# A change to a kernel

A Trainium2 kernel in raw Bass. Each change is traced through the code before it is run; then its result is given, and at the end why.

## The inputs

From the reference program:

~~~python
D_MODEL = 1024
BATCH = 1
SEQ = 1024
DEPTH = 1
DEC_BATCH = 8
DEC_SEQ = 8
PAST_LEN = 1024
PAGE_SIZE = 128
HEAD_DIM = 64
NSA_HEADS = 8
NSA_KV_HEADS = 2
NSA_GROUP = NSA_HEADS // NSA_KV_HEADS
NSA_W = NSA_HEADS * HEAD_DIM
NSA_KV_W = NSA_KV_HEADS * HEAD_DIM
CMP_LEN = 32
CMP_STRIDE = 16
CMP_HID = 128
SLC_BLOCK = 64
SLC_TOPK = 16
WINDOW = 512
RET_HEADS = 4
RET_W = RET_HEADS * HEAD_DIM
RET_CHUNK = 64
MEM_HEADS = 4
MEM_W = MEM_HEADS * HEAD_DIM
N_MEM = 256
MIX_W = NSA_W + RET_W + MEM_W
IN_SIZES = (NSA_W, 2 * NSA_KV_W, 2 * NSA_KV_W, 2 * NSA_KV_W, 3 * NSA_HEADS, NSA_W, RET_W, RET_W, RET_W, RET_W, MEM_W, MEM_W)
IN_W = 2 * NSA_W + 6 * NSA_KV_W + 3 * NSA_HEADS + 4 * RET_W + 2 * MEM_W
Q_BLOCK = 128
ROPE_BASE = 10000.0
EPS = 1e-6
NEG_INF = -1e30
SCALE = HEAD_DIM ** -0.5
kernel_name = 'hymba_nsa_retention_decoder_step'
_drawn_inputs = setup_inputs
def setup_inputs(seed: int = 0) -> dict:
    key = jax.random.key(seed)
    ks = jax.random.split(key, 24)
    f32 = jnp.float32
    nrm = lambda k, s, sc: jax.random.normal(k, s, f32) * sc
    n_pages = PAST_LEN // PAGE_SIZE
    n_used = DEC_BATCH * n_pages
    n_pool = n_used + n_used // 4
    wb = min(WINDOW, PAST_LEN)
    page_table = jax.random.permutation(ks[8], n_pool)[:n_used].reshape(DEC_BATCH, n_pages).astype(jnp.int32)
    return {
        'x_prompt': nrm(ks[0], (BATCH, SEQ, D_MODEL), 1.0),
        'mem_prompt': nrm(ks[1], (BATCH, N_MEM, D_MODEL), 1.0),
        'x_sample': nrm(ks[2], (DEC_BATCH, DEC_SEQ, D_MODEL), 1.0),
        'cache_nsa_cmp': nrm(ks[3], (DEPTH, n_pool, PAGE_SIZE, 2, NSA_KV_HEADS, HEAD_DIM), 1.0),
        'cache_nsa_slc': nrm(ks[4], (DEPTH, n_pool, PAGE_SIZE, 2, NSA_KV_HEADS, HEAD_DIM), 1.0),
        'cache_nsa_win': nrm(ks[5], (DEPTH, DEC_BATCH, wb, 2, NSA_KV_HEADS, HEAD_DIM), 1.0),
        'state_ret': nrm(ks[6], (DEPTH, DEC_BATCH, RET_HEADS, HEAD_DIM, HEAD_DIM), 1.0),
        'cache_mem': nrm(ks[7], (DEPTH, DEC_BATCH, N_MEM, 2, MEM_HEADS, HEAD_DIM), 1.0),
        'page_table': page_table,
        'ln_mix': 1.0 + nrm(ks[9], (DEPTH, D_MODEL), 0.05),
        'w_in': nrm(ks[10], (DEPTH, D_MODEL, IN_W), D_MODEL ** -0.5),
        'cmp_pe': nrm(ks[11], (DEPTH, 2, CMP_LEN, HEAD_DIM), 0.1),
        'cmp_w1': nrm(ks[12], (DEPTH, 2, CMP_LEN * HEAD_DIM, CMP_HID), (CMP_LEN * HEAD_DIM) ** -0.5),
        'cmp_b1': nrm(ks[13], (DEPTH, 2, CMP_HID), 0.02),
        'cmp_w2': nrm(ks[14], (DEPTH, 2, CMP_HID, HEAD_DIM), CMP_HID ** -0.5),
        'ret_gn': 1.0 + nrm(ks[15], (DEPTH, RET_W), 0.05),
        'ln_mem': 1.0 + nrm(ks[16], (DEPTH, D_MODEL), 0.05),
        'w_mem_kv': nrm(ks[17], (DEPTH, D_MODEL, 2 * MEM_W), D_MODEL ** -0.5),
        'w_out': nrm(ks[18], (DEPTH, MIX_W, D_MODEL), MIX_W ** -0.5),
        'ln_final': 1.0 + nrm(ks[19], (D_MODEL,), 0.05),
    }
def setup_inputs(seed=0):
    import zlib
    import numpy as np
    out = dict(_drawn_inputs(seed))
    spreads = {}
    factors = {'cache_nsa_cmp': 2.764,
     'cache_nsa_slc': 4.878,
     'cmp_pe': 5.637,
     'cmp_b1': 8.0,
     'ret_gn': 4.299,
     'cache_mem': 3.24}
    for name, (base, spread) in spreads.items():
        noise = np.random.default_rng([zlib.crc32(name.encode()), seed]).standard_normal(out[name].shape)
        drawn = base * np.exp(spread * noise) if base else spread * noise
        out[name] = jnp.asarray(drawn.astype(out[name].dtype))
    for name, factor in factors.items():
        out[name] = (out[name] * factor).astype(out[name].dtype)
    return out
~~~

## The kernel

This version passes the check below. Parts that the changes do not touch are left out, as marked.

~~~python
import numpy as np
import concourse.bass as bass
from concourse import mybir
F32 = mybir.dt.float32
F32R = mybir.dt.float32r
BF16 = mybir.dt.bfloat16
I32 = mybir.dt.int32
ALU = mybir.AluOpType
ACT = mybir.ActivationFunctionType
AX = mybir.AxisListType
D = 1024
T = 1024
NDB, DS = 8, 8
NS_TOK = NDB * DS
PAST, PAGE, NPOOL = 1024, 128, 80
NPG = PAST // PAGE
HD = 64
QT = T // 128
NT = QT + 1
NM = 256
WIN = 512
INW = 3352
KT = D // 128
SCALE = HD ** -0.5
EPS = 1e-6
# ... lines 26 to 32 stand in the diff
    return NS_TOK if n == QT else 128
def tile_col(n):
    return 128 * n if n <= QT else T + NS_TOK + 128 * (n - NT)
def constants():
# ... lines 37 to 46 left out
    rb, rs = r // 64, r % 8
    new = []
    for p in range(4):
        j = np.arange(64)
        new.append(np.where((j[None, :] // 8 == 2 * p + rb[:, None]) & (j[None, :] % 8 <= rs[:, None]), 0.0, NEG))
    winh = np.where(np.arange(8)[None, :] <= rs[:, None], NEG, 0.0)
    c["c_mask"] = np.concatenate([causal, tail] + cmpm + new + [winh], axis=1).astype(f)
    half = HD // 2
# ... lines 55 to 61 left out
    dd = np.concatenate([dq, dk], axis=1)
    c["c_rope"] = np.concatenate([(dd[:, :, None] * cs[:, None, :]).reshape(-1, 256), (dd[:, :, None] * sn[:, None, :]).reshape(-1, 256)], axis=1).astype(f)
    m_le_n = (q <= k).astype(f)
    same_b = (q // 8 == k // 8).astype(f)
    c["c_ret"] = np.concatenate([m_le_n, (m_le_n * same_b), (q // 64 == k // 64).astype(f)], axis=1).astype(f)
# ... lines 67 to 71 left out
    c["c_col"] = np.stack(dec + selkv + selh + selb + [rs], axis=1).astype(f)
    c["c_sum"] = ((r[:, None] // 32 == r[None, :] // 32) & (rs[:, None] == rs[None, :])).astype(f)
# ... lines 74 to 86 left out
class Link:
    def __init__(self, eng, sem):
        self.eng, self.sem, self.n = eng, sem, 0
    def do(self, ins):
        self.n += 1
        ins.then_inc(self.sem, 1)
    def wait(self):
        self.eng.wait_ge(self.sem, self.n)
    def step(self, ins):
        self.do(ins)
        self.wait()
def build(nc, io):
# ... lines 99 to 101 left out
    def S(name):
        if name not in sem:
            sem[name] = nc.alloc_semaphore(name)
        return sem[name]
    hD = nc.dram_tensor("h_scratch", [T + NS_TOK, INW], F32, kind="Internal").ap()
    oD = nc.dram_tensor("o_scratch", [NDB * 64, 3 * HD], F32, kind="Internal").ap()
# ... lines 108 to 117 left out
    new_mem = io["new_mem"][0, 0].rearrange("m a h d -> m (a h d)")
# ... lines 119 to 123 left out
    ident = fix("ident", [128, 128])
# ... lines 125 to 130 left out
    OC = fix("OC", [128, NT, 256])
    oc_end = fix.at
    small = fix("small", [128, 160])
# ... lines 134 to 137 left out
    HST = 4
# ... lines 139 to 184 left out
    rsq = rg("rsq", [128, 256])
# ... lines 186 to 191 left out
    gnb = rg("gnb", [128, 256])
# ... lines 193 to 208 left out
    P = [rp(f"P{i}", [128, T]) for i in range(2)]
# ... lines 210 to 231 left out
    VM = rp("VM", [128, 2, 256])
# ... lines 233 to 241 left out
    SG = ru("SG", [128, 2, NPG, 256])
    MK = nc.alloc_sbuf_tensor_at("s_MK", [128, 4, 2, 512], F32, offset=sg_at)
    wg_at = ru.at
    WG = ru("WG", [128, 2, 4, 256])
# ... lines 246 to 254 left out
    PC = ru("PC", [128, 64])
    pw_at = ru.at
    PW = ru("PW", [128, WIN + 64])
# ... lines 258 to 264 left out
    qs = rq("qs", [NS_TOK, 4, 2, HD])
# ... lines 266 to 271 left out
    OMs = ru("OMs", [128, 2, HD])
    OSp = [ru(f"OSp{i}", [128, 3, HD]) for i in range(2)]
# ... lines 274 to 280 left out
    on_s = ru("on_s", [NS_TOK, 8, 3, HD])
    om_s = ru("om_s", [NS_TOK, 4, HD])
# ... lines 283 to 302 left out
    UNITS = [(i, l) for i, g in BLOCKS for l in (range(4 * g, 4 * g + 4) if g < 4 else (16, 17))]
    NV = len(UNITS)
# ... lines 305 to 319 left out
    sm_before = [sum(per_unit(l) for _, l in UNITS[:v]) for v in range(NV)]
    D_ORDER = [QT] + sorted(range(QT), key=lambda i: of_tile[i][-1])
    NITEM = NDB // 2 + 1
# ... lines 323 to 331 stand in the diff
        return 128 * (t // 4), 256 * (t % 4)
    def trunk():
        jobs, steps, late = [], [], []
# ... lines 335 to 341 left out
        steps.extend([("x", 0), ("split_a", ("w", 0)), ("hl", 0), ("split_b", ("w", 0))])
        jobs.append((0, 0))
        late.append(0)
        steps.extend([("job_a", 0), ("x", 1), ("job_b", 0), ("ss", 0), ("hl", 1), ("ss", 1)])
        for n in range(2, NT + 2):
            steps.append(("x", n))
            steps.append(("hl", n))
            if n == 2:
                steps.extend([("split_a", ("w", 1)), ("split_b", ("w", 1))])
# ... lines 351 to 354 left out
            steps.extend([("rs", n - 2), ("ss", n)])
            if n == 6:
                steps.extend([("split_a", ("c", 0)), ("split_b", ("c", 0))])
# ... lines 358 to 369 left out
        steps.extend([("rs", NT), ("rs", NT + 1)])
# ... lines 371 to 384 left out
        groups += [[("r_fin", 0), ("r_s_out", 0), ("load_k", 0)], [], [], [], [], [("ktr", 0), ("ktr", 1)], [("ktr", 2), ("ktr", 3)], [("ktr", 4), ("maskb", 0)], [("qtr", 0), ("qtr", 1)], [("qtr", 2)]]
        fill = []
        for j in range(2, NCH):
            tiles = (NT, NT + 1) if j in MEM_CHUNKS else range(NT)
            for i, t in enumerate(tiles):
                if j + 1 < NCH and i == (0 if j in MEM_CHUNKS else 4):
                    steps.append(("split_a", ("w", j + 1)))
                if j + 1 < NCH and i == (1 if j in MEM_CHUNKS else 5):
# ... lines 393 to 396 left out
                if groups:
                    group = groups.pop(0)
                    steps.extend(group)
# ... lines 400 to 405 stand in the diff
    proj_jobs, b_steps = trunk()
    ring = [e for what, e in b_steps if what == "split_b"]
    ring_at = {e: 2 * k for k, e in enumerate(ring)}
    def by_act(j):
        return j in ACT_CHUNKS
    def evac_count(q, act):
        return sum(by_act(j) == act for j, _ in proj_jobs[:q + 1])
    def wait_evac(eng, q):
        act = by_act(proj_jobs[q][0])
        eng.wait_ge(S("h_evac_act") if act else S("h_evac_dve"), evac_count(q, act))
    last_job, first_job = {}, {}
    for q, (j, t) in enumerate(proj_jobs):
        last_job[j] = q
        first_job.setdefault(j, q)
    def wait_stored(eng, q):
        for i in range(HST):
            eng.wait_ge(S(f"h_out{i}"), 16 * len(range(i, q + 1, HST)))
# ... lines 423 to 445 left out
    def split_hi(act, e, halves):
        for half in halves:
            m = ring_at[e] + half
            act.wait_ge(S(f"w_in{half}"), 16 * (m // 2 + 1))
            if half == 0 and e[0] == "w" and e[1] >= 2:
                act.wait_ge(S("h_mm"), last_job[e[1] - 2] + 1)
# ... lines 452 to 454 left out
            if e[0] == "w":
                for k in range(4):
                    nc.scalar.activation(hi[:, k], raw[:, k], ACT.Copy, scale=split_gain(e, 4 * half + k)).then_inc(S("w_hi"), 1)
            else:
                nc.scalar.copy(hi, raw).then_inc(S("w_hi"), 1)
    def split_lo(dve, e, halves):
        for half in halves:
# ... lines 462 to 464 left out
            if e[0] == "w":
                for k in range(4):
                    dve.wait_ge(S("w_hi"), before + k + 1)
                    ins = nc.vector.scalar_tensor_tensor(out=lo[:, k], in0=raw[:, k], scalar=split_gain(e, 4 * half + k), in1=hi[:, k].bitcast(F32), op0=ALU.mult, op1=ALU.subtract)
# ... lines 469 to 485 left out
        ch, cl = tile_col(t) + (NS_TOK if t > QT else 0), tile_col(t) - (NS_TOK if t > QT else 0)
# ... lines 487 to 495 left out
    def x_split(n, g, dst):
        at = tile_col(n) + (NS_TOK if n > QT and dst is xhi or n == QT and dst is xlo else -NS_TOK if n > QT else 0)
        return (xhi if n == QT else dst)[:, 4 * g:4 * g + 4, at:at + tile_rows(n)]
    def sp_trunk(sp):
# ... lines 500 to 510 left out
        for what, n in b_steps:
# ... lines 512 to 521 left out
            elif what == "gather" and n == NDB // 2:
                sp.wait_ge(S("c_regroup"), 4 * n)
                wait_stored(sp, last_job[0])
                sp.dma_start(G[0:64].rearrange("c p a k d -> c p (a k d)"),
                             hD[0:T, C_KVC:C_KVC + 256].rearrange("(c p) n -> c p n", p=16)).then_inc(S("g_new"), 16)
            elif what == "load_rc":
                sp.wait_ge(S("c_regroup"), 2 * NIDX)
                sp.dma_start(retc[:], io["c_ret"]).then_inc(S("r_const"), 16)
                sp.dma_start(gnb[:], io["ret_gn"].to_broadcast([128, 256])).then_inc(S("r_const"), 16)
                wait_stored(sp, last_job[4])
# ... lines 532 to 546 left out
            elif what == "r_s_out":
                sp.wait_ge(S("r_ns"), 4)
                for i in range(4):
                    pr, par = i // 2, i % 2
                    q = slice(64 * par, 64 * par + 64)
                    sp.dma_start(io["new_ret_s"][0, :, 2 * pr + par].rearrange("b d e -> d b e"), BDs[q, :, pr, q]).then_inc(S("r_stout"), 16)
            elif what == "load_k":
# ... lines 554 to 560 stand in the diff
                sp.dma_start(mraw[:], io["c_mask"]).then_inc(S("p_m"), 16)
# ... lines 562 to 568 stand in the diff
            sp.wait_ge(S("r_rope"), n - 1)
        r = tile_rows(n)
        sp.dma_start(rr[n % 2][0:r], hD[128 * n:128 * n + r, C_QR:C_QR + 768]).then_inc(S(f"r_in{n % 2}"), 16)
        sp.dma_start(rt[n % 2][0:r], io["c_rope"][128 * n:128 * n + r, :]).then_inc(S(f"r_in{n % 2}"), 16)
    def load_q(sp, i):
# ... lines 574 to 579 left out
        for j in range(2):
            sp.dma_start(qd[par[i]][64 * j:64 * j + 64], qD[:, 128 * i:128 * i + 128].rearrange("(h d) t -> d h t", d=HD)).then_inc(S(f"p_q{par[i]}"), 16)
    def pool_trunk(pool):
        ch = Link(pool, S("r_pool"))
# ... lines 584 to 586 left out
        pool.dma_start(pD[:, :, 0:1], io["page_table"].rearrange("b (p o q) -> (b p) o q", o=1, q=1).to_broadcast([NDB * NPG, NPG, 1]), allow_slow_non_contiguous=True).then_inc(S("row_in"), 16)
# ... lines 588 to 593 left out
        ch.step(pool.tensor_tensor(rowf[:], rowf[:], colc[:, 18:19].to_broadcast([128, NDB // 2]), ALU.add))
        ch.step(pool.tensor_copy(rowi[1][:], rowf[:]))
        for what, n in b_steps:
            if what == "gather" and n < NDB // 2:
                if n >= 1:
                    pool.wait_ge(S("c_regroup"), 4 * n)
                pool.indirect_dma_start(G[:].rearrange("c p a k d -> c (p a k d)"), None,
                                        io["cache_nsa_cmp"][0].rearrange("o (c p) a k d -> (o c) (p a k d)", p=16),
                                        bass.IndirectOffsetOnAxis(ap=rowi[1][:, n:n + 1], axis=0)).then_inc(S("g_in"), 16)
# ... lines 603 to 612 left out
            elif what == "ev":
# ... lines 614 to 617 left out
                if turned(j, t):
                    at, tok = turned_parts(j, t)
                    at += 256 * Q_CHUNKS.index(j)
                    pool.dma_start(qD[at:at + 128, tok:tok + 256], hst[n % HST][:, 0:256]).then_inc(S(f"h_out{n % HST}"), 16)
                    continue
                dst = new_mem[128 * (t - NT):128 * (t - NT) + 128, c:c + w] if j in MEM_CHUNKS else hD[128 * t:128 * t + r, c:c + w]
                pool.dma_start(dst, hst[n % HST][0:r, 0:w]).then_inc(S(f"h_out{n % HST}"), 16)
# ... lines 625 to 656 left out
    def rope(pool, ch, n):
# ... lines 658 to 669 left out
        ch.wait()
        ch.do(pool.tensor_tensor(o[:, :, 0], rtmp[0:r, 0], rtmp[0:r, 1], ALU.subtract))
        pool.tensor_tensor(o[:, :, 1], rtmp[0:r, 2], rtmp[0:r, 3], ALU.add).then_inc(S("r_rope"), 1)
    def rstd(t):
        return small[0:tile_rows(t), 48 + t:49 + t]
    def pe_trunk(pe):
# ... lines 676 to 740 left out
        nc.tensor.transpose(bank(7, 2 * KT), graw[:], ident[0:2 * KT, 0:2 * KT]).then_inc(S("gain_tr"), 1)
        for what, n in b_steps:
            if what == "x":
# ... lines 744 to 747 left out
                for g in range(2):
# ... lines 749 to 751 left out
                    for k in range(4):
                        l = nc.tensor.transpose(bank(4 + i % 4)[:, 128 * k:128 * k + r], xraw[n % NX][0:r, 128 * (4 * g + k):128 * (4 * g + k) + 128], ident[0:r, 0:r])
                    l.then_inc(S("x_tr"), 1)
            elif what == "rrow":
                pe.wait_ge(S("x_rs"), QT)
                pe.wait_ge(S("c_lo"), 4 * NIDX)
                for t in range(QT):
                    l = nc.tensor.transpose(bank(4 + t // 4)[:, 128 * (t % 4):128 * (t % 4) + 128], rstd(t).to_broadcast([128, 128]), ident[:])
# ... lines 760 to 769 left out
            elif what == "pe":
                pe.wait_ge(S("c_const"), 64)
                pe.wait_ge(S("x_lo"), 2 * (NT + 2))
                nc.tensor.transpose(bank(7, 32), pe_raw[:], ident[0:32, 0:32]).then_inc(S("c_pe"), 1)
# ... lines 774 to 781 left out
            elif what == "r_o":
                r_output(pe, n)
            elif what == "r_o2":
                pe.wait_ge(S("r_ns"), 1)
# ... lines 786 to 791 stand in the diff
                    for pr in range(2):
                        for m in range(2):
                            l = nc.tensor.transpose(bank(4)[:, 256 * pr + 128 * m:256 * pr + 128 * m + 128], Kmt[:, m, 128 * pr:128 * pr + 128], ident[:])
                else:
                    for j in range(4):
                        l = nc.tensor.transpose(bank(4 + n)[:, 128 * j:128 * j + 128], Ktok[:, n // 2, 4 * (n % 2) + j, :], ident[:])
# ... lines 798 to 801 left out
    def ct_views(c, dst):
        r = irows(item(c // 4)[0])
        return (dst[c % 2][:, :, 0:2 * r].rearrange("p k (v c) -> p k v c", v=2),
                bank(4 + c % 2).rearrange("p (k v c) -> p k v c", k=2, v=2)[:, :, :, 0:r])
    def pe_views(c, dst):
        v, g = c // 4, c % 4
        return dst[c % 2][:, :, 256:258], pe_t[:, 16 * v:16 * v + 16].rearrange("p (l k) -> p k l", l=2)[:, 2 * g:2 * g + 2, :]
# ... lines 809 to 818 left out
    def act_trunk(act):
        act.dma_start(ident[:], io["c_ident"]).then_inc(S("ident_in"), 16)
# ... lines 821 to 829 left out
        for what, n in b_steps:
            if what == "ss":
# ... lines 832 to 835 left out
                nc.scalar.activation(xsq[0:r, :], xraw[n % NX][0:r, :], ACT.Square, accum_out=small[0:r, n:n + 1]).then_inc(S("x_ss"), 1)
            elif what == "rs":
                r = tile_rows(n)
                act.wait_ge(S("x_ms"), n + 1)
                nc.scalar.activation(small[0:r, 32 + n:33 + n], small[0:r, 16 + n:17 + n], ACT.Sqrt).then_inc(S("x_sd"), 1)
            elif what == "hl":
                hi(n)
            elif what == "rrow":
                act.wait_ge(S("c_kv"), kv_count(NIDX - 1))
                for g in range(2):
                    act.wait_ge(S("rrow_tr"), g + 1)
# ... lines 847 to 852 stand in the diff
                if t == QT:
                    act.wait_ge(S("h_fold"), sum(by_act(k) and u == QT for k, u in proj_jobs[:n + 1]))
                    src = dst[:, 0:w_n[j]]
                else:
                    act.wait_ge(S("h_mm"), n + 1)
# ... lines 858 to 864 stand in the diff
                    nc.scalar.activation(dst[:, 0:256], src, ACT.Silu, scale=rstd(t)).then_inc(S("h_evac_act"), 1)
            elif what == "tr":
                if n >= 2:
                    act.wait_ge(S("c_mm"), n - 1)
                if n < 8:
# ... lines 870 to 872 left out
                    dst, src = pe_views(n, cthi)
                    nc.scalar.copy(dst, src).then_inc(S("c_peh"), 1)
                act.wait_ge(S("c_tr"), n + 1)
                dst, src = ct_views(n, cthi)
                nc.scalar.copy(dst, src).then_inc(S("c_hi"), 1)
            elif what == "gelu":
# ... lines 879 to 886 left out
                nc.scalar.activation(hid[n % 2][:, 0:m, 0:63], bank(6, 64 * m).rearrange("p (g c) -> p g c", c=64)[:, :, 0:63],
                                     ACT.Gelu_apprx_tanh, bias=small[:, 64 + v:65 + v]).then_inc(S("c_gelu"), 1)
# ... lines 889 to 901 left out
            elif what == "r_fin":
                act.wait_ge(S("r_ve"), 1)
                nc.scalar.activation(small[:, 116:152], small[:, 80:116], ACT.Sqrt).then_inc(S("r_sd"), 1)
            elif what == "qtr":
# ... lines 906 to 908 left out
            elif what == "ktr":
                act.wait_ge(S("p_ktr"), n + 1)
                for kv in range(2):
                    hv, _, src = k_views(n, kv)
                    nc.scalar.copy(hv, src).then_inc(S("p_khi"), 1)
    def dve_trunk(dve):
        ch = Link(dve, S("x_dve"))
# ... lines 916 to 936 left out
        for what, n in b_steps:
            if what == "ss":
                r = tile_rows(n)
                dve.wait_ge(S("x_ss"), n + 1)
                nc.vector.tensor_scalar(small[0:r, 16 + n:17 + n], small[0:r, n:n + 1], 1.0 / D, EPS, ALU.mult, ALU.add).then_inc(S("x_ms"), 1)
                if n == 1:
                    dve.wait_ge(S("const_in"), 16)
                    dve.wait_ge(S("ident_in"), 16)
                    nc.vector.tensor_copy(identb[:], ident[:]).then_inc(S("identb"), 1)
            elif what == "rs":
                r = tile_rows(n)
                dve.wait_ge(S("x_sd"), n + 1)
                ch.step(nc.vector.reciprocal(small[0:r, 48 + n:49 + n], small[0:r, 32 + n:33 + n]))
                rsqrt_polish(dve, ch, small[0:r, 48 + n:49 + n], small[0:r, 16 + n:17 + n], small[0:r, 64 + n:65 + n])
                nc.vector.tensor_copy(small[0:r, 64 + n:65 + n], small[0:r, 48 + n:49 + n]).then_inc(S("x_rs"), 1)
# ... lines 952 to 955 left out
            elif what == "ev" and proj_jobs[n][1] == QT:
# ... lines 957 to 960 left out
                dst, at = hst[n % HST][0:NS_TOK, 0:w_n[j]], 512 * (n % 4)
                ch.step(nc.vector.tensor_copy(dst, psum[NS_TOK:2 * NS_TOK, at:at + w_n[j]]))
                if by_act(j):
                    nc.vector.tensor_tensor(dst, dst, job_out(n), ALU.add).then_inc(S("h_fold"), 1)
                else:
                    ch.step(nc.vector.tensor_tensor(dst, dst, job_out(n), ALU.add))
                    nc.vector.tensor_scalar(dst, dst, rstd(QT), None, ALU.mult).then_inc(S("h_evac_dve"), 1)
            elif what == "ev" and not by_act(proj_jobs[n][0]):
# ... lines 969 to 972 left out
                dst = hst[n % HST][0:tile_rows(t), 0:w_n[j]]
                if turned(j, t):
                    _, tok = turned_parts(j, t)
                    dve.wait_ge(S("rrow"), 2)
                    nc.vector.tensor_tensor(dst, job_out(n), rrow[:, tok:tok + 256], ALU.mult).then_inc(S("h_evac_dve"), 1)
                else:
                    nc.vector.tensor_scalar(dst, job_out(n), rstd(t), None, ALU.mult).then_inc(S("h_evac_dve"), 1)
            elif what == "tr":
                dve.wait_ge(S("c_hi"), n + 1)
                if n < 8:
                    dst, src = pe_views(n, ctlo)
                    hv, _ = pe_views(n, cthi)
                    nc.vector.tensor_tensor(dst, src, hv.bitcast(F32), ALU.subtract).then_inc(S("c_pel"), 1)
                dst, src = ct_views(n, ctlo)
                hv, _ = ct_views(n, cthi)
                nc.vector.tensor_tensor(dst, src, hv.bitcast(F32), ALU.subtract).then_inc(S("c_lo"), 1)
# ... lines 989 to 991 left out
            elif what == "gelu":
                u, v = item(n)
                if u == 0:
                    dve.wait_ge(S("c_mm"), 4 * n + 4)
                    nc.vector.tensor_tensor(small[:, 64 + v:65 + v], psum[:, 512 * 6 + 256:512 * 6 + 257], b1[:, v:v + 1], ALU.add).then_inc(S("c_bias"), 1)
# ... lines 997 to 1009 left out
                rv.finish()
            elif what == "ktr":
                for kv in range(2):
# ... lines 1013 to 1019 stand in the diff
            elif what == "maskb":
                dve.wait_ge(S("p_m"), 16)
                nc.vector.tensor_copy(maskb[:], mraw[:]).then_inc(S("p_maskb"), 1)
    KV_BANKS = (5, 6, 4, 5)
    def r_transposes(pe, n):
# ... lines 1025 to 1032 left out
        for i in range(4):
            l = nc.tensor.transpose(bank(4)[:, 128 * i:128 * i + r], ro[n % 2][0:r, 128 * i:128 * i + 128], ident[0:r, 0:r])
# ... lines 1035 to 1082 left out
    class retention_dve:
        def __init__(self, dve):
            self.dve, self.ch = dve, Link(dve, S("r_dve"))
        def start(self):
            dve = self.dve
            self.ch.step(nc.vector.memset(small[:, 80:116], 1.0))
# ... lines 1089 to 1103 left out
        def norm(self, n):
# ... lines 1105 to 1108 left out
            oc = OC[0:r, n].rearrange("p (h e) -> p h e", h=4)
            mu, var = small[0:r, 152:156], small[0:r, 80 + 4 * n:84 + 4 * n]
            ch.step(nc.vector.tensor_reduce(out=mu, in_=o, op=ALU.add, axis=AX.X))
            ch.step(nc.vector.tensor_scalar(mu, mu, 1.0 / HD, None, ALU.mult))
# ... lines 1113 to 1119 stand in the diff
            if n < QT:
                for pr in range(2):
                    o = 512 * 4 + 128 * pr
# ... lines 1123 to 1125 left out
                ch.step(nc.vector.tensor_tensor(kvt[:, 0:2], kvt[:, 0:2], BD[:], ALU.add))
# ... lines 1127 to 1129 left out
            else:
                for g in banks:
# ... lines 1132 to 1134 left out
                    for i in range(4):
                        ch.do(nc.vector.tensor_tensor(kvt[:, i], psum[:, o + 128 * i:o + 128 * i + 128], bdm, ALU.mult))
                    ch.wait()
                    ch.step(nc.vector.tensor_tensor(kvt[:], kvt[:], BDs[:, 2 * g:2 * g + 2].rearrange("p b r e -> p (b r) e"), ALU.add))
                    for pr in range(2):
                        l = nc.vector.tensor_scalar(BDs[:, 2 * g:2 * g + 2, pr], kvt[:].rearrange("p (b r) e -> p b r e", b=2)[:, :, pr], colc[:, 2 + pr:3 + pr], None, ALU.mult)
                    l.then_inc(S("r_ns"), 1)
                    dve.wait_ge(S("r_ns"), g + 1)
        def finish(self):
            dve, ch = self.dve, self.ch
            v, sd, rs = small[:, 80:116], small[:, 116:152], small[:, 116:152]
            nc.vector.tensor_scalar(v, v, 1.0 / HD, EPS, ALU.mult, ALU.add).then_inc(S("r_ve"), 1)
            dve.wait_ge(S("r_sd"), 1)
            ch.step(nc.vector.reciprocal(rs, sd))
            rsqrt_polish(dve, ch, rs, v, small[:, 0:36])
# ... lines 1150 to 1157 stand in the diff
        ch.step(nc.vector.tensor_scalar(tmp, tmp, -0.5, 1.5, ALU.mult, ALU.add))
        last = nc.vector.tensor_tensor(y, y, tmp, ALU.mult)
        if done is None:
# ... lines 1161 to 1171 left out
    def softmaxes(v):
        i, l = UNITS[v]
        base, at = 1024 * ((v + 1) % 2), sm_before[v]
        if l >= 16:
            m = l - 16
            return [(at + j, 24 + 2 * m + j, 3, 2 * m + j, 0, NM, [(base + 512 * j, NM)], 256 * j) for j in range(2)]
        g, j = l // 4, l % 2
        h, k0 = g + 4 * j, 0 if l % 4 < 2 else max(0, i - WIN // 128)
        n = 128 * (i + 1 - k0)
        halves = [(base, n)] if n <= 512 else [(base, n // 2), (base + 512, n // 2)]
        if l % 4 < 2:
            return [(at, 6 * g + j, 0, h, 0, n, halves, 0)]
        if k0 == 0:
            halves = [(base + NC, n)] if n + NC <= 512 else [(base + NC, n // 2), (base + 512 + NC, n // 2)]
            c_at = base
        else:
            c_at = base + 512 + (n // 2 if i == QT - 1 else 448)
        return [(at, 6 * g + 2 + j, 1, h, k0, n, halves, 0), (at + 1, 6 * g + 4 + j, 2, h, 0, 64, [(c_at, NC)], 640)]
    def score_parts(v):
        i, l = UNITS[v]
        if l < 16 and l % 4 >= 2:
            (_, _, _, h, k0, n, halves, _), (_, _, _, _, _, _, ((c_at, _),), _) = softmaxes(v)
# ... lines 1194 to 1205 left out
        for _, _, b, h, _, _, views, _ in softmaxes(v):
# ... lines 1207 to 1211 left out
    def tiles_of(v):
        return [(a, k, 128) for a, s in enumerate(softmaxes(v)) for k in range((s[5] + 127) // 128)]
# ... lines 1214 to 1229 left out
    def schedule():
        chunks, steps, waiting, outs = [], [], [], []
        act_of, turn, ranks = [], [0], {}
        def add(c):
# ... lines 1234 to 1353 left out
    for what, n in p_steps:
# ... lines 1355 to 1364 left out
    def sm_count(v):
        return softmaxes(v)[-1][0] + 1
# ... lines 1367 to 1376 left out
    def y_out(n, jj):
        t = D_ORDER[n]
        dst = io["y_prompt"][0, 128 * t:128 * t + 128, :] if t < QT else io["y_sample"].rearrange("b s d -> (b s) d")
        return dst if jj is None else dst[:, 512 * jj:512 * jj + 512]
    def sp_attend(sp):
# ... lines 1382 to 1399 left out
        sp.dma_start(kvn[0:NS_TOK], srows[:, C_KVS:C_KVS + 512]).then_inc(S("s_const"), 16)
        sp.dma_start(csum[:], io["c_sum"]).then_inc(S("s_const"), 16)
        sp.dma_start(cblk[:], io["c_blk"]).then_inc(S("s_const"), 16)
# ... lines 1403 to 1408 stand in the diff
        for what, n in p_steps:
            if what == "load_q":
                load_q(sp, n)
# ... lines 1412 to 1419 left out
            elif what == "load_fin":
                sp.wait_ge(S("o_out"), 16 * (NPAIR + 2))
                for b in range(NDB):
                    sp.dma_start(on_s[DS * b:DS * b + DS], oD[64 * b:64 * b + 64, :].rearrange("(h s) (r d) -> s h r d", s=DS, d=HD)).then_inc(S("on_in"), 16)
# ... lines 1424 to 1430 left out
            elif what == "load_m":
                t = D_ORDER[n]
                if n == 0:
                    sp.wait_ge(S("p_qs"), 3 * (QT - 1))
                    sp.wait_ge(S("s_mxo"), 16)
                    sp.dma_start(gf[:], io["ln_final"].rearrange("(o n) -> o n", o=1).to_broadcast([128, D])).then_inc(S("d_const"), 16)
# ... lines 1437 to 1440 left out
            elif what == "load_x":
                t = D_ORDER[n]
                if n == 0:
                    sp.wait_ge(S("p_qk"), NV)
# ... lines 1445 to 1459 left out
    def pe_attend(pe, finish):
# ... lines 1461 to 1467 left out
        def qk(v):
# ... lines 1469 to 1480 left out
            for _, _, b, h, k0, n, views, _ in softmaxes(v):
# ... lines 1482 to 1504 left out
        def transposes(c):
# ... lines 1506 to 1529 left out
            elif kind[0] == "sq":
# ... lines 1531 to 1535 left out
                for pr in range(2):
                    l = nc.tensor.transpose(o[:, 384 + 64 * pr:448 + 64 * pr], qms[:, 128 * pr:128 * pr + 128], ident[0:64, 0:64])
            elif kind[0] == "mk":
                b = kind[1]
                pe.wait_ge(S(f"m_in{b // 4}"), 64)
                for pr in range(2):
                    for m in range(2):
                        l = nc.tensor.transpose(o[:, 256 * pr + 128 * m:256 * pr + 128 * m + 128], MKs[b // 4][:, b % 4, m, 128 * pr:128 * pr + 128], ident[:])
# ... lines 1544 to 1550 left out
            elif kind[0] == "mt":
                g = kind[1]
                pe.wait_ge(S("m_exp"), g + 1)
                for m in range(2):
                    l = nc.tensor.transpose(o[:, 128 * m:128 * m + 128], PM[:, 128 * m:128 * m + 128], ident[:])
# ... lines 1556 to 1561 left out
            elif kind[0] == "kt":
# ... lines 1563 to 1567 left out
                for j in range(4):
                    src = SG[:, k // 2, 4 * (k % 2) + j, 0:128] if k < 4 else WG[:, k - 4, j, 0:128]
                    l = nc.tensor.transpose(o[:, 128 * j:128 * j + 128], src, ident[:])
# ... lines 1571 to 1590 left out
            elif kind[0] == "st":
                _, p, part = kind
                pe.wait_ge(S("s_exp"), 3 * p + (2 if part == 2 else 3))
                for j, (k, w) in enumerate(S_CHUNKS[part]):
                    l = nc.tensor.transpose(o[0:w, 128 * j:128 * j + 128], s_prob(k, w), ident[:])
            else:
# ... lines 1597 to 1608 left out
                for k in range(4):
                    for b, rows in pair:
                        nc.tensor.matmul(o[rows, 256:384], PTS[:, 8 + k, rows], WG[:, b, k, 128:256], start=k == 0, stop=False, skip_group_check=True)
# ... lines 1612 to 1622 stand in the diff
            else:
                sides = [[(p, k, w) for p, (_, k, w) in enumerate(p_chunks[pair[0]][2])]] * 2
            for m in range(len(sides[0])):
                for j in range(2):
# ... lines 1627 to 1629 left out
                    _, num, b, h, k0, keys = softmaxes(vj)[a][0:6]
# ... lines 1631 to 1634 left out
                    kv = HD * (h // 4)
                    val = VM[:, k, HD * h:HD * h + HD] if b == 3 else VC[0:w, NDB, kv:kv + HD] if b == 2 else V[:, b, k0 + k, kv:kv + HD]
# ... lines 1637 to 1658 left out
        for what, n in p_steps:
# ... lines 1660 to 1680 left out
    def sample_copy(eng, copy, c, sem):
        kind, src = p_chunks[c], bank(4 + c % 3)
        eng.wait_ge(S("p_tr"), c + 1)
        if kind[0] == "mk":
            copy(KTm[:, kind[1] % 4], src.rearrange("p (r m) -> p r m", r=2)).then_inc(sem, 1)
        elif kind[0] == "mt":
            copy(PTM[:], src[:, 0:256].rearrange("p (j c) -> p j c", j=2)).then_inc(sem, 1)
        elif kind[0] == "kt":
            k = kind[2]
            copy(KTs[:, k // 2, 512 * (k % 2):512 * (k % 2) + 512] if k < 4 else KTw[:, k - 4, :], src).then_inc(sem, 1)
        elif kind[0] == "sw":
            copy(PW[:, 0:WIN], src).then_inc(sem, 1)
        else:
            part = S_CHUNKS[kind[2]]
            w, n = part[0][1], len(part)
            copy(PTS[0:w, part[0][0]:part[0][0] + n, :], src[0:w, 0:128 * n].rearrange("p (j c) -> p j c", j=n)).then_inc(sem, 1)
# ... lines 1697 to 1706 left out
    kv_copies = [(io["new_cmp_p"][0, 0].rearrange("t a k d -> t (a k d)"), kv_rows(C_KVC)),
                 (io["new_slc_p"][0, 0].rearrange("t a k d -> t (a k d)"), kv_rows(C_KVS)),
                 (io["new_win_p"][0, 0].rearrange("t a k d -> t (a k d)"), kv_rows(C_KVW)[T - WIN:T]),
                 (io["new_cmp_s"][0].rearrange("b t a k d -> (b t) (a k d)"), kv_new(C_KVC)),
# ... lines 1711 to 1717 stand in the diff
            dst = (PC[:, 0:63], PW[:], PSl[:])[j]
            nc.scalar.activation(dst, dst, ACT.Exp, bias=snb[:, 4 + j:5 + j], scale=SCALE, accum_out=ssm[:, 4 + j:5 + j]).then_inc(S("s_exp"), 1)
        for what, n in p_steps:
            if what == "sm":
# ... lines 1722 to 1729 left out
                for s in softmaxes(v):
                    g = s[0]
                    dst = P[v % 2][:, s[7]:s[7] + s[5]]
                    if len(s[6]) == 2:
                        dst = dst.rearrange("p (a b) -> p a b", a=2)
                    nc.scalar.activation(dst, s_view(s), ACT.Exp, bias=nb[:, g % NNB:g % NNB + 1],
                                         accum_out=ssum[:, par[i], s[1]:s[1] + 1]).then_inc(S("p_exp"), 1)
            elif what == "t":
                kind = p_chunks[n]
                if kind[0] == "x":
                    act.wait_ge(S("p_tr"), n + 1)
                    if kind[1] < 2:
                        act.wait_ge(S("p_qk"), NV)
# ... lines 1743 to 1763 left out
            elif what == "me":
                act.wait_ge(S("m_nb"), n + 1)
                nc.scalar.activation(PM[:], PM[:], ACT.Exp, bias=snb[:, n:n + 1], scale=SCALE, accum_out=ssm[:, n:n + 1]).then_inc(S("m_exp"), 1)
# ... lines 1767 to 1776 left out
            elif what == "y":
                r = tile_rows(D_ORDER[n])
                for jj in range(2):
# ... lines 1780 to 1782 left out
                    nc.scalar.activation(y_half(yo, n, jj), y_half(yt, n, jj), ACT.Square, accum_out=small[0:r, n + 80 * jj:n + 80 * jj + 1]).then_inc(S("d_ss"), 1)
                act.wait_ge(S("d_ms"), n + 1)
                nc.scalar.activation(small[0:r, 32 + n:33 + n], small[0:r, 16 + n:17 + n], ACT.Sqrt).then_inc(S("d_sd"), 1)
                if n == NT - 1:
                    act.wait_ge(S("d_y"), 2 * n + 1)
                    act.wait_ge(S("y_rs"), 1)
                    nc.scalar.activation(y_half(yo, n, 0), y_half(yo, n, 0), ACT.Copy, scale=small[0:r, 48 + n:49 + n]).then_inc(S("y_fin"), 1)
                    act.wait_ge(S("y_fin"), 1)
                    act.dma_start(y_out(n, 0), y_half(yo, n, 0)).then_inc(S("y_last"), 16)
    def dve_attend(dve):
        ch = Link(dve, S("p_dve"))
# ... lines 1794 to 1811 left out
        def normalize(c):
# ... lines 1813 to 1820 left out
            nc.vector.tensor_tensor(Oi[n % 2][:, 0:n_g, :], bank(4 + c % 3, n_g * HD).rearrange("p (u d) -> p u d", d=HD),
                                    w.rearrange("p (u o) -> p u o", o=1).to_broadcast([128, n_g, HD]), ALU.mult).then_inc(S("pt_dve"), 1)
# ... lines 1823 to 1826 left out
        def sample_chunk(c):
# ... lines 1828 to 1836 left out
            elif kind[0] == "mv":
# ... lines 1838 to 1844 left out
                nc.vector.scalar_tensor_tensor(out=t, in0=oh[:, 3], scalar=colc[:, 9:10], in1=t, op0=ALU.mult, op1=ALU.add).then_inc(S("pt_dve"), 1)
                wait_chunk_read(dve, c)
                nc.vector.tensor_scalar(t, t, ssm[:, 2 + g:3 + g], None, ALU.mult).then_inc(S("m_o"), 1)
            elif kind[0] == "sc":
# ... lines 1849 to 1852 left out
                ch.wait()
# ... lines 1854 to 1861 left out
            elif kind[0] == "ss":
                a = kind[2]
                nc.vector.tensor_tensor(PSl[:, 512 * a:512 * a + 512].rearrange("p (n c) -> p n c", c=64), o.rearrange("p (n c) -> p n c", c=64),
                                        sel[:, 8 * a:8 * a + 8].rearrange("p (n o) -> p n o", o=1).to_broadcast([128, 8, 64]), ALU.add).then_inc(S("pt_dve"), 1)
            else:
# ... lines 1867 to 1875 left out
                nc.vector.scalar_tensor_tensor(out=t[:], in0=oh[:, :, 1], scalar=colc[:, 5:6], in1=t[:], op0=ALU.mult, op1=ALU.add).then_inc(S("pt_dve"), 1)
                wait_chunk_read(dve, c)
                nc.vector.tensor_tensor(t[:], t[:], rs3[:].rearrange("p (r o) -> p r o", o=1).to_broadcast([128, 3, HD]), ALU.mult).then_inc(S("s_o"), 1)
        for what, n in p_steps:
# ... lines 1880 to 1922 left out
            elif what == "y":
# ... lines 1924 to 1927 left out
                for jj in range(2):
# ... lines 1929 to 1935 left out
                    nc.vector.tensor_tensor(y_half(yt, n, jj), psum[0:r, o:o + 512], x, ALU.add).then_inc(S("d_sum"), 1)
# ... lines 1937 to 1941 left out
                nc.vector.scalar_tensor_tensor(out=v, in0=small[0:r, 80 + n:81 + n], scalar=1.0 / D, in1=v0, op0=ALU.mult, op1=ALU.add).then_inc(S("d_ms"), 1)
# ... lines 1943 to 1968 left out
        on = o[:].rearrange("p (b j) d -> p b (j d)", b=3)
# ... lines 1970 to 1983 left out
        ch = Link(pool, S("p_pool"))
# ... lines 1985 to 2011 left out
        for what, n in p_steps:
# ... lines 2013 to 2089 left out
def kernel(**inputs):
# ... lines 2091 to 2094 left out
    for name, a in {**inputs, **constants()}.items():
        a = np.ascontiguousarray(a)
        arrays[f"in_{name}"] = a
        io[name] = nc.dram_tensor(f"in_{name}", a.shape, mybir.dt.from_np(a.dtype), kind="ExternalInput").ap()
    for name, shape in _OUTS:
        io[name] = nc.dram_tensor(f"out_{name}", shape, F32, kind="ExternalOutput").ap()
# ... lines 2101 to 2103 left out
~~~

## The check

Each version is built for the chip and then run in the instruction-level simulator with its race detector on. The run must end, and the outputs must be finite and agree with the reference within bounds. A version can fail by a data race, a semaphore race, a deadlock, NaN or inf, wrong values, a read of memory that it has not written, or a refusal by the build. The simulator fills memory that was never written with NaN and refuses most reads of bytes that still belong to an earlier tile.

## Change 1, to the kernel above

~~~diff
--- before.py
+++ after.py
@@ -26,7 +26,7 @@
 NEG = -1e30
 C_QN, C_KVC, C_KVS, C_KVW, C_G, C_ZN, C_QR, C_ZR, C_QM, C_ZM = 0, 512, 768, 1024, 1280, 1304, 1816, 2584, 2840, 3096
 CHUNKS = [(0, 512, 256), (0, 768, 256), (0, 1816, 256), (0, 2072, 256), (0, 2328, 256), (0, 1024, 280), (1, 0, 256), (0, 1304, 256),
-          (1, 256, 256), (0, 256, 256), (0, 2840, 256), (0, 0, 256), (0, 1560, 256), (0, 2584, 256), (0, 3096, 256)]
+          (0, 256, 256), (0, 2840, 256), (0, 0, 256), (0, 1560, 256), (0, 2584, 256), (0, 3096, 256), (1, 256, 256)]
 NCH = len(CHUNKS)
 LOG_G = np.log1p(-np.exp2(-5.0 - np.arange(4)))
 def tile_rows(n):
@@ -323,9 +323,9 @@
     NIDX = 2 * NITEM
     item = lambda idx: (idx // 2, idx % 2)
     irows = lambda u: 128 if u < NDB // 2 else 64
-    ACT_CHUNKS = (5, 7, 12, 13, 14)
-    MEM_CHUNKS = (6, 8)
-    Q_CHUNKS = (11, 9, 10)
+    ACT_CHUNKS = (5, 7, 11, 12, 13, 14)
+    MEM_CHUNKS = (6, 14)
+    Q_CHUNKS = (10, 8, 9)
     def turned(j, t):
         return j in Q_CHUNKS and t < QT
     def turned_parts(j, t):
@@ -400,6 +400,7 @@
                     fill += [(len(jobs) + 1, e) for what, e in group if what == "split_b"]
                 while fill and fill[0][0] <= len(jobs):
                     steps.append(("load_w", fill.pop(0)[1]))
+        steps.extend([("table", 0), ("qlo", 0), ("qlo", 1), ("qlo", 2)])
         evict(0)
         assert not groups, len(groups)
         return jobs, steps
@@ -554,7 +555,7 @@
                 sp.wait_ge(S("r_done"), NT)
                 sp.wait_ge(S("r_use"), NT)
                 sp.wait_ge(S("r_stout"), 16 * 6)
-                wait_stored(sp, last_job[11])
+                wait_stored(sp, last_job[10])
                 for br, c in enumerate((C_KVS, C_KVW)):
                     sp.dma_start(Ktok[:, br], hD[0:T, c:c + 128].rearrange("(t p) n -> p t n", p=128)).then_inc(S(f"p_k{br}"), 16)
                 sp.dma_start(Kmt[:], new_mem[:, 0:256].rearrange("(t p) n -> p t n", p=128)).then_inc(S("p_k2"), 16)
@@ -562,7 +563,6 @@
                 load_q(sp, FIRST)
                 for br, c in enumerate((C_KVS, C_KVW)):
                     sp.dma_start(V[:, br], hD[0:T, c + 128:c + 256].rearrange("(t p) n -> p t n", p=128)).then_inc(S("p_v"), 16)
-                sp.dma_start(VM[:], new_mem[:, 256:512].rearrange("(t p) n -> p t n", p=128)).then_inc(S("p_v"), 16)
     def load_r(sp, n):
         if n >= 2:
             sp.wait_ge(S("r_use"), n - 1)
@@ -786,6 +786,7 @@
                 r_states((6, 7)).then_inc(S("r_use"), 1)
             elif what == "ktr":
                 pe.wait_ge(S(f"p_k{n // 2}"), 16)
+                pe.wait_ge(S("r_ns"), 4)
                 pe.wait_ge(S("r_done"), NT)
                 if n == 4:
                     pe.wait_ge(S("p_klo"), 2)
@@ -847,6 +848,9 @@
                     nc.scalar.activation(rrow[:, 512 * g:512 * g + 512], bank(4 + g), ACT.Copy, scale=SCALE).then_inc(S("rrow"), 1)
             elif what in ("split_a", "split_b"):
                 split_hi(act, n, (int(what == "split_b"),))
+            elif what == "table":
+                act.wait_ge(S("r_done"), 2 * NT)
+                nc.scalar.activation(small[:, 152:153], ident[:, 0:1], ACT.Exp).then_inc(S("p_table"), 1)
             elif what == "ev" and by_act(proj_jobs[n][0]):
                 j, t = proj_jobs[n]
                 src, dst = job_out(n), hst[n % HST][0:tile_rows(t)]
@@ -858,7 +862,9 @@
                     if n >= HST:
                         act.wait_ge(S(f"h_out{n % HST}"), 16 * (n // HST))
                 act.wait_ge(S("x_rs"), NT + 2)
-                if j == 5:
+                if j == NCH - 1:
+                    nc.scalar.activation(dst[:, 0:256], src, ACT.Copy, scale=rstd(t)).then_inc(S("h_evac_act"), 1)
+                elif j == 5:
                     nc.scalar.activation(dst[:, 0:256], src[:, 0:256], ACT.Copy, scale=rstd(t)).then_inc(S("h_part"), 1)
                     nc.scalar.activation(dst[:, 256:280], src[:, 256:280], ACT.Sigmoid, scale=rstd(t)).then_inc(S("h_evac_act"), 1)
                 else:
@@ -1013,7 +1019,7 @@
                     dve.wait_ge(S("p_khi"), 2 * n + kv + 1)
                     hv, lv, src = k_views(n, kv)
                     nc.vector.tensor_tensor(lv, src, hv.bitcast(F32), ALU.subtract).then_inc(S("p_klo"), 1)
-            elif what == "qtr":
+            elif what == "qlo":
                 dve.wait_ge(S("q0_hi"), n + 1)
                 dve.wait_ge(S("h_mm"), last_job[NCH - 2] + 1)
                 nc.vector.tensor_tensor(QB[0][:, 4 * n:4 * n + 4, :], qd[0][:, 4 * n:4 * n + 4, :], QA[0][:, 4 * n:4 * n + 4, :].bitcast(F32), ALU.subtract).then_inc(S("q0_lo"), 1)
@@ -1113,7 +1119,9 @@
             nc.vector.tensor_tensor(oc, o, mu.rearrange("p (h o) -> p h o", o=1).to_broadcast([r, 4, HD]), ALU.subtract).then_inc(S("r_o"), 1)
             dve.wait_ge(S("r_o"), n + 1)
             ch.step(nc.vector.tensor_tensor(rsq[0:r], OC[0:r, n], OC[0:r, n], ALU.mult))
-            ch.step(nc.vector.tensor_reduce(out=var, in_=rsq[0:r].rearrange("p (h e) -> p h e", h=4), op=ALU.add, axis=AX.X))
+            ch.do(nc.vector.tensor_reduce(out=var, in_=rsq[0:r].rearrange("p (h e) -> p h e", h=4), op=ALU.add, axis=AX.X))
+            nc.vector.tensor_tensor(OC[0:r, n], OC[0:r, n], gnb[0:r], ALU.mult).then_inc(S("r_done"), 1)
+            ch.wait()
         def state(self, n, banks):
             dve, ch, bdm = self.dve, self.ch, retc[:, 256:384]
             dve.wait_ge(S("r_use"), n + 1) if n < QT else dve.wait_ge(S("r_kvs"), 1)
@@ -1150,8 +1158,8 @@
             for n in range(NT):
                 r = tile_rows(n)
                 oc = OC[0:r, n].rearrange("p (h e) -> p h e", h=4)
-                ch.step(nc.vector.tensor_tensor(oc, oc, rs[0:r, 4 * n:4 * n + 4].rearrange("p (h o) -> p h o", o=1).to_broadcast([r, 4, HD]), ALU.mult))
-                nc.vector.tensor_tensor(OC[0:r, n], OC[0:r, n], gnb[0:r], ALU.mult).then_inc(S("r_done"), 1)
+                dve.wait_ge(S("r_done"), NT)
+                nc.vector.tensor_tensor(oc, oc, rs[0:r, 4 * n:4 * n + 4].rearrange("p (h o) -> p h o", o=1).to_broadcast([r, 4, HD]), ALU.mult).then_inc(S("r_done"), 1)
     def rsqrt_polish(dve, ch, y, v, tmp, done=None):
         ch.step(nc.vector.tensor_tensor(tmp, y, y, ALU.mult))
         ch.step(nc.vector.tensor_tensor(tmp, tmp, v, ALU.mult))
@@ -1403,6 +1411,7 @@
         sp.dma_start(pt[:], io["page_table"].rearrange("b p -> (b p)").rearrange("(a n) -> a n", a=1)).then_inc(S("s_const"), 16)
         load_mem(0)
         load_mem(1)
+        sp.dma_start(VM[:], new_mem[:, 256:512].rearrange("(t p) n -> p t n", p=128)).then_inc(S("p_k2"), 16)
         for o, c, w in ((0, C_ZN, 512), (512, C_ZR, 256), (768, C_ZM, 256)):
             sp.dma_start(zs[:, o:o + w], srows[:, c:c + w]).then_inc(S("s_z"), 16)
         sp.dma_start(gs[:], srows[:, C_G:C_G + 24]).then_inc(S("s_z"), 16)
@@ -1612,11 +1621,14 @@
                 for b, rows in pair:
                     l = nc.tensor.matmul(o[rows, 256:384], PTS[:, T_NEWW, rows], kvn[:, 384:512], start=False, stop=True, skip_group_check=True)
             l.then_inc(S("p_tr"), 1)
+        first_mem = min(v for v in range(NV) if any(s[2] == 3 for s in softmaxes(v)))
         def pv(pair):
             v = p_chunks[pair[0]][1]
             i, l = UNITS[v]
             if pair[0] == p_index[0]:
-                pe.wait_ge(S("p_v"), 48)
+                pe.wait_ge(S("p_v"), 32)
+            if v == first_mem:
+                pe.wait_ge(S("p_k2"), 16)
             wait_chunks_read(pe, pair)
             if l >= 16:
                 sides = [[(p, k, 128) for p, (a, k, _) in enumerate(p_chunks[pair[0]][2]) if a == j] for j in range(2)]
@@ -1711,7 +1723,6 @@
                  (io["new_slc_s"][0].rearrange("b t a k d -> (b t) (a k d)"), kv_new(C_KVS)),
                  (io["new_win_s"][0, :, WIN - DS:WIN].rearrange("b t a k d -> b t (a k d)"), kv_new(C_KVW).rearrange("(b t) n -> b t n", b=NDB))]
     def act_attend(act):
-        nc.scalar.activation(small[:, 152:153], ident[:, 0:1], ACT.Exp).then_inc(S("p_table"), 1)
         act.wait_ge(S("h_mm"), len(proj_jobs))
         def sample_exp(p, j):
             act.wait_ge(S("s_nb"), 3 * p + j + 1)
~~~

### Trace

1. Hunks in order.
- `CHUNKS`: the memory V chunk `(1, 256, 256)` moves from index 8 to 14.
- `ACT_CHUNKS`, `MEM_CHUNKS`, `Q_CHUNKS`: renumbered.
- `trunk`: steps `table` and `qlo` 0..2 are added before `evict(0)`.
- `load_k`: `last_job[11]` becomes `last_job[10]`, and the `VM` load that incremented `p_v` goes.
- PE `ktr`: a wait on `r_ns` 4 is added.
- ACT `table`: waits for `r_done` 2*NT, writes `small[:, 152:153]`, increments `p_table`.
- ACT `ev`: a Copy branch for job chunk 14.
- DVE: the low half of the queries runs at `qlo`, not at `qtr`.
- `norm`: multiplies `OC` by `gnb` and increments `r_done`. `finish`: waits for `r_done` NT, multiplies by `rs`, increments `r_done`.
- `sp_attend`: the `VM` load appears, on `p_k2`.
- `pv`: `p_v` wait 48 becomes 32, and a `p_k2` wait of 16 is added at `first_mem`.
- `act_attend`: the Exp of `p_table` leaves.

2. Renumbering. Old indices 9, 10, 11 are columns 256, 2840 and 0. They are now 8, 9, 10. Old `Q_CHUNKS` (11, 9, 10) named columns 0, 256, 2840, and new (10, 8, 9) names the same columns in the same order, so `qD` keeps its row layout. Old 12, 13, 14 (1560, 2584, 3096) are now 11, 12, 13, all in `ACT_CHUNKS` and all reaching the Silu branch. Chunk 14 is memory V and must not get Silu; `if j == NCH - 1` with `ACT.Copy` and `rstd(t)` supplies the plain scaling that DVE gave before. Its tiles are NT and NT+1, so the `t == QT` fold never applies. `MEM_CHUNKS` (6, 14) matches the entries with leading 1.

3. `load_k` reads K columns of `hD` (chunks 1 and 5), `new_mem[:, 0:256]` (chunk 6) and `qD` (chunks 8 to 10). `wait_stored(sp, last_job[10])` counts every store up to the end of chunk 10, so it covers all four. `V` comes from chunks 1 and 5. Moving `VM` out is necessary, since its source is now written by chunk 14.

4. Does the moved `VM` load see finished stores of chunk 14? It stands after `load_mem(1)` in `sp_attend`. The start of that function is left out. The neighbouring loads read `srows` at C_ZM, a late chunk, so some store wait must exist there, but the printed lines do not show its count. This stays open and is not counted as a fault.

5. `r_done` counts. `norm` runs for n = 0..8 and increments once each: 9 = NT. `finish` increments once for each n: 18 = 2*NT. The wait for NT within `finish` is met before its first multiply, and its own later increments only raise the value. The multiplication by `gnb` has the previous `ch.step` of `rsq` behind it, so `OC` is not changed under the square. The variance reduce reads `rsq`, not `OC`, and `ch.wait()` collects it. Load of `gnb`: it shares `r_const` with `retc`; the wait in DVE's `start` is left out. Readers of `OC` in the attend phase on the pool engine are also left out.

6. What does `r_done` at NT now protect? `load_k` and `ktr` used it for the end of `finish`. `finish` no longer reads `gnb` or any region buffer shown except fixed `OC` and `small`. State work after the last norm writes `kvt`, `BDs` and ends with `r_ns` 4. SP has `r_stout` 96 behind `r_ns` 4, and PE now has its own `r_ns` wait, which orders bank 4 to 6 reads of the state before the `ktr` transposes.

7. `table`: column 152 is also `mu` in `norm`. The last reader of `mu` precedes the norm increments, and `r_done` 18 is later still. Deadlock question: ACT blocks until DVE has done `r_fin`; DVE reaches that in its own earlier steps, needing ACT's `r_sd`, issued at ACT's own `r_fin`, before `table`. DVE then waits at `qlo` for `h_mm` at `last_job[13]`+1. Those matmuls may need banks freed by ACT, and ACT's block ends with `finish`, which stands before `qlo` on DVE. No cycle.

8. `qlo` needs `q0_hi` n+1, incremented at ACT's `qtr`, a prior step. `QB[0]` has its write held until chunk 13's matmuls are done, the same bound by index as before.

9. `VM` semaphore. Increments on `p_k2`:
- `sp.dma_start(Kmt[:], ...).then_inc(S(f"p_k2"), 16)` in `load_k`, taking it 0 to 16.
- `sp.dma_start(VM[:], ...).then_inc(S("p_k2"), 16)` in `sp_attend`, taking it 16 to 32.

Waits: PE at `ktr` 4 has `S(f"p_k{n // 2}"), 16`, that is `p_k2` 16, for `Kmt`. PE at `first_mem` has `pe.wait_ge(S("p_k2"), 16)`. With `Kmt` landed the value is already 16, and the same queue has already passed that very threshold. The second wait therefore holds nothing. The value that proves `VM` landed is 32.

10. Does anything else order `VM` before `VM[:, k, HD * h:HD * h + HD]` in the memory matmuls? `p_v` now counts the two `V` loads only, 16 + 16 = 32. Waits on `s_z`, `s_const` or `m_in` concern other DMAs. The Trainium skill's DMA page states that nothing orders DMAs across the 16 engines and that only the full increment means all data landed. No printed line waits for `p_k2` at 32. Later `pv` calls go through the same test and have no further wait. The matmul's read of `VM` and the DMA's write are therefore unordered.

11. Is it a semaphore race instead? That would need VM's increments to be able to meet the `ktr` wait. The load stands in `sp_attend`, and its source needs chunk 14's stores, whose matmuls come after `ktr` 4 on PE. If the hidden store wait of step 4 exists, Kmt's increments alone meet the threshold. The plain memory race remains either way.

12. Other edges. `p_v` 32 is right for `V`, since both increments come from the two loads. The Copy branch writes SBUF `hst` from PSUM with a per-partition scale, legal on ACT. Removing the Exp from `act_attend` leaves `p_table` with one increment, as before.

13. Weighing. The renumbering, the retention reordering and the table move hold on the printed lines, with the hidden waits noted. The met-first fault is the `first_mem` wait, whose threshold belongs to `Kmt`: the PE read of `VM` has no order against the load that fills it, on every schedule. The race detector should name the unordered pair. The forecast is a data race on `VM`.

Verdict before the run: it fails with a data race (chance of passing: 5 in 100).

### Result

The version failed with a data race.

~~~text
RaceCondition: Single-core race (core 0)
READ(p_VM_142) without proper synchronization with prior op WRITE(p_VM_142) that updates p_k2 to 32, but this READ only waited on p_k2 >= 16. The prior op is SDMA packets on HWDGE queue of SP (qSPDynamicHW) engines 0,1,2,3,4,5,6,7,8,9,10,11,12,13,14,15 (#106 on engine 0).
Prior Instruction I-401 :  SP DMACopy out=[dt.float32@p_VM_142_set:[[512, 128], [256, 2], [1, 256]]] in=[dt.float32@out_new_mem_set+256:[[512, 128], [65536, 2], [1, 256]]] queue=qSPDynamicHW mode=Copy oob_is_err=True cce_op=AluOpType.bypass single_packet=False ant_dge_precooked=True  update:S[p_k2]+=16
Current Instruction I-6348 :  PE Matmult wait:S[p_ot]>=7 out=[dt.float32@psum_set+3584:[[4096, 64], [1, 128]]] in=[dt.float32@p_PT0_129_set:[[512, 128], [1, 128]], dt.float32@p_VM_142_set:[[512, 128], [1, 64]]] start_tensor_calc=True stop_tensor_calc=False tile_size=(128, 64) tile_position=(0, 0) 
~~~

## Trying a fix

Step 9 of the trace found this fault. In the message, the write of `VM` by I-401 takes `p_k2` to 32, while the matmul I-6348 that reads it has waited on `p_k2` >= 16 only, the count that `Kmt` supplies. The `first_mem` wait has to ask for 32.

~~~diff
--- before.py
+++ after.py
@@ -1629,5 +1629,5 @@
                 pe.wait_ge(S("p_v"), 32)
             if v == first_mem:
-                pe.wait_ge(S("p_k2"), 16)
+                pe.wait_ge(S("p_k2"), 32)
             wait_chunks_read(pe, pair)
             if l >= 16:
~~~

At 32 both `Kmt` and `VM` have landed in full, so every later memory matmul on PE follows the load. The `ktr` wait for 16 stays sound if `VM` is issued after `Kmt` has landed, which likely follows from a left-out store wait for chunk 14. The load itself waits for nothing that a memory `pv` supplies on the printed lines, so no deadlock is expected. The remaining risk is a second fault behind the first, on left-out lines. Chance of passing: 88 in 100.

The patched version passed the check.

The run confirms that a threshold of 32 orders the `VM` load before the memory matmuls, in the simulator only, since the patched version was not run on a chip. The patch cures the fault: PE now waits for both loads on `p_k2`, and every part of the change stays. The forecast guessed at a left-out store wait before the `VM` load; the pass reported no race there but does not show that line.

## Why change 1 failed

The deciding rule comes from the Trainium skill's DMA page: only the full increment means that all of a DMA's data has landed, and an intermediate value of the count does not tell which bytes have. Before the change `VM` was the third load on `p_v`, and the wait for 48 counted it. A chip has no ordering here either, so a late load would give the matmul old bytes and wrong values. How often the load would be that late is not run.

The trace in hindsight. The forecast of the trace was right, and steps 9 and 10 decided it.

Step 4 left the store wait for chunk 14 open, and step 5 the Pool readers of `OC`, both on left-out lines. The patched version changes neither and passes, so the simulator found no fault there. Step 11's claim that chunk 14's matmuls follow `ktr` 4 rests on the partly unprinted `trunk`; the run reported a memory race, not a semaphore race. Step 7's freedom from a cycle is borne out by the patched version's pass in the simulator.

To carry over. When a DMA load shares a semaphore with an earlier load, sum all increments up to and including its own, and check that its consumer waits for that total, or is ordered after the load by another wait, and does not rely on a value the earlier load alone reaches. A later DMA on the same semaphore must not be able to supply part of that total.
